# A change to a kernel

A Trainium2 kernel in raw Bass. Each change is traced through the code before it is run; then its result is given, and at the end why.

## The inputs

From the reference program:

~~~python
D_MODEL = 2048
BATCH = 1
SEQ = 256
DEPTH = 2
EPS = 1e-6
LRU_HEADS = 12
LRU_HEAD_DIM = 128
LRU_WIDTH = LRU_HEADS * LRU_HEAD_DIM
CONV_WIDTH = 4
LRU_C = 8.0
DIL_PATTERNS = ((128, 1), (512, 4), (2048, 16))
N_DIL = 3
ATT_HEADS_PER_GROUP = 4
ATT_HEAD_DIM = 128
ATT_HEADS = N_DIL * ATT_HEADS_PER_GROUP
ATT_WIDTH = ATT_HEADS * ATT_HEAD_DIM
ATT_OUT = ATT_HEADS_PER_GROUP * ATT_HEAD_DIM
EVEN_SIZES = (LRU_WIDTH, LRU_WIDTH, ATT_WIDTH, ATT_WIDTH, ATT_WIDTH, ATT_OUT)
EVEN_IN = 2 * LRU_WIDTH + 3 * ATT_WIDTH + ATT_OUT
EVEN_OUT = LRU_WIDTH + ATT_OUT
GLA_HEADS = 4
GLA_DK = 128
GLA_DV = 256
GLA_KW = GLA_HEADS * GLA_DK
GLA_VW = GLA_HEADS * GLA_DV
GLA_RANK = 16
GLA_TAU = 16.0
GLA_CHUNK = 64
SG_GROUPS = 4
SG_GROUP_DIM = 256
SG_WIDTH = SG_GROUPS * SG_GROUP_DIM
SG_CHUNK = 128
ODD_SIZES = (GLA_KW, GLA_KW, GLA_VW, GLA_RANK, GLA_VW, SG_WIDTH, SG_WIDTH, SG_WIDTH)
ODD_IN = 2 * GLA_KW + 2 * GLA_VW + GLA_RANK + 3 * SG_WIDTH
ODD_OUT = GLA_VW + SG_WIDTH
def setup_inputs(seed=0):
    out = dict(first_inputs(seed))
    for name, value in second_inputs(seed + 1).items():
        if name != "x":
            out[name + "_2"] = value
    return out
def setup_inputs(seed=0):
    import zlib
    import numpy as np
    out = dict(_drawn_inputs(seed))
    spreads = {}
    factors = {'hgrn_norm_g_2': 8.0, 'gdn_norm_g_2': 8.0, 'nsa_cmp_pos_2': 6.089}
    for name, (base, spread) in spreads.items():
        noise = np.random.default_rng([zlib.crc32(name.encode()), seed]).standard_normal(out[name].shape)
        drawn = base * np.exp(spread * noise) if base else spread * noise
        out[name] = __import__('jax').numpy.asarray(drawn.astype(out[name].dtype))
    for name, factor in factors.items():
        out[name] = (out[name] * factor).astype(out[name].dtype)
    return out
~~~

## The kernel

This version passes the check below. Parts that the changes do not touch are left out, as marked.

~~~python
from contextlib import ExitStack
import numpy as np
import concourse.bass as bass
from concourse import mybir
F32 = mybir.dt.float32
F32R = mybir.dt.float32r
I32 = mybir.dt.int32
ALU = mybir.AluOpType
ACT = mybir.ActivationFunctionType
AX = mybir.AxisListType
MUL, ADD, SUB, MAX, MIN = ALU.mult, ALU.add, ALU.subtract, ALU.max, ALU.min
D = 2048
EPS = 1e-6
SQ = 128.0 ** -0.5
NRAW = 3
# ... lines 16 to 22 stand in the diff
C_ID = 0
C_ZERO = 128
# ... lines 25 to 34 left out
COL_AT = {}
# ... lines 36 to 71 left out
def bc(ap, shape):
    return ap.to_broadcast(shape)
# ... lines 74 to 142 left out
        self.sq = sb("sq", [128, 512])
        self.rb = sb("rb", [128, 256])
        self.banks = [ctx.enter_context(nc.psum_tensor(f"ps{i}", [128, 512], F32))[:, :] for i in range(8)]
        self.ident = self.cst[:, C_ID:C_ID + 128]
        self.tri = self.cst[:, C_TRI:C_TRI + 128]
        self.one = self.cst[:, C_ONE:C_ONE + 128]
# ... lines 149 to 163 left out
        at, _ = COL_AT[name]
        return self.col[:, at + i:at + i + n]
    def lev(self, level):
        return self.cst[:, C_LEV + level * 128:C_LEV + (level + 1) * 128]
    def cell(self, n, *key):
        if key not in self.cells:
            self.cells[key] = self.st_n
            self.st_n += n
            assert self.st_n <= 768
        at = self.cells[key]
        return self.st[:, at:at + n]
# ... lines 175 to 181 left out
        self.l1_gb = sb("gb", [128, 4, 256])
# ... lines 183 to 196 left out
        self.l2_gd = sb("gd", [128, 2, 1024])
        self.l2_ee = sb("e", [128, 2, 1024])
        self.l2_at = sb("at", [128, 1024])
        self.l2_ac = sb("ac", [128, 512])
        self.l2_hn = sb("hn", [128, 1024])
# ... lines 202 to 208 left out
        at = [0]
        def take(n):
            o = at[0]
            at[0] += n
            assert at[0] <= 20864, at
            return ar[:, o:o + n]
        self.l3_gn = take(256)
        self.l3_sm = take(128)[:, 0:96].rearrange("p (a n) -> p a n", a=2)
        oall = take(4096)
        self.l3_o = [oall[:, i * 1024:(i + 1) * 1024].rearrange("p (a n) -> p a n", a=2) for i in range(4)]
# ... lines 219 to 221 left out
        self.l3_vb = take(1024).rearrange("p (a n) -> p a n", a=2)
        self.l3_kb = take(1024)
        self.l3_dt = take(1536)
        self.l3_lt = take(1536)
        self.l3_at = take(1536)
        self.l3_tm = take(1024)
        self.l3_tt = take(1024)
# ... lines 229 to 232 left out
        at[0] = base
        self.l3_k, e1, e2, self.l3_ha = (take(1024) for _ in range(4))
        self.l3_hc = take(512)
        self.l3_e = [e1, e2, take(1024)]
        at[0] = base + 8704
        qfv = [zm[:, 0:3072], take(3072)]
        self.l3_q, self.l3_f = ([qfv[g][:, i * 1024:(i + 1) * 1024] for g in range(2)] for i in range(2))
        self.l3_v = [qfv[g][:, 2048:3072].rearrange("p (a n) -> p a n", a=2) for g in range(2)]
        self.l3_m = zm.rearrange("p (a n) -> p a n", a=2)
        self.l3_ho = self.l3_k.rearrange("p (a n) -> p a n", a=2)
# ... lines 243 to 252 left out
        self.l4_kw = sb("kw", [128, 4, 256])
# ... lines 254 to 276 left out
        self.rate = (1, 1)
# ... lines 278 to 280 left out
    def wait_ge(self, *event):
        if event not in self.k.value:
            assert not self.k.counted, event
            return
        name, n = self.k.value[event]
        if self.seen.get(name, 0) < n:
            self.seen[name] = n
            self.e.wait_ge(self.k.sem(name), n)
    def up(self, name, *key, frees=()):
        self.last = self.k.add(name, 1, key)
        for b in frees:
            self.k.value["free", b.i, b.n] = self.last
        return self.k.sem(self.last[0]), 1
# ... lines 294 to 304 left out
    def bank(self, *key):
        return self.k.banks[key]
    def bg(self, gen, rate=(1, 1)):
        self.bgs.append(gen)
        self.rate = rate
# ... lines 310 to 338 left out
    def proj(self, n_tiles):
        for _ in range(2 * n_tiles):
            self.ahead()
            self.used += 1
            self.tick()
# ... lines 344 to 376 left out
        for i, (tt, n0, n1) in enumerate(((0, 0, 2), (0, 2, 4), (1, 0, 2), (1, 2, 3), (1, 3, 4))):
# ... lines 378 to 385 left out
        self.e.tensor_tensor(m.cell(n, "rs", *key), m.cell(n, "var", *key), m.cst[:, C_HALF:C_HALF + n],
                             ALU.pow).then_inc(*self.up("rstd", *key))
# ... lines 388 to 391 left out
    def headnorm(self, nh, tag):
        for tt in range(2):
            self.rsqrt(nh, tag, tt)
# ... lines 395 to 411 left out
        for tt in range(2):
# ... lines 413 to 418 left out
        L4 = m.l3_lt.rearrange("p (h b t) -> p h b t", h=4, b=3)
# ... lines 420 to 470 left out
class Scalar(Lane):
# ... lines 472 to 490 left out
        acc = m.cell(8, "ss", norm)[:, 4 * tt + nb:4 * tt + nb + 1]
# ... lines 492 to 502 left out
        for tt in range(2):
# ... lines 504 to 509 left out
        for nb in range(4):
# ... lines 511 to 533 left out
        for _ in range(6):
# ... lines 535 to 550 left out
        for nb in range(4):
# ... lines 552 to 563 left out
    def boundary(self, tag, part, nbs, src, root, norm=None, name=None):
        sq = lambda nb, tt: self.square(root, tt, nb, src[:, tt, nb * 512:(nb + 1) * 512], "out", tag, part, nb, tt)
        self.ahead()
        self.feed()
        for nb in nbs:
# ... lines 569 to 571 left out
        for nb in nbs[:-1]:
# ... lines 573 to 584 left out
    def turn(self, tag, c0, nch, read):
        m, e = self.m, self.e
        for c in range(0, nch, 2):
            self.wait_ge("turn", tag, c)
            self.wait_ge(*read(c))
            b = self.bank("turn", tag, c)
            e.activation(m.xhi[:, c0 + c:c0 + c + 2, :], halves(b.t), ACT.Copy).then_inc(*self.up("turn_hi", tag, c))
            yield
    def to_lhs(self, tag, src, c, n, *events):
        m = self.m
# ... lines 595 to 606 stand in the diff
            self.proj(len(ks))
            ns = slice(nb * 512, (nb + 1) * 512)
            for tt in range(2):
                xs = (m.x if dst is None else dst)[:, tt, ns]
                if dst is not None and first:
                    self.wait_ge("acc", tag, part, nb)
                    b = self.bank("acc", tag, part, nb, tt)
                    e.activation(xs, b.t, ACT.Copy).then_inc(*self.up("evicted", tag, nb, tt, frees=[b]))
                if last:
                    self.square(norm, tt, nb, xs, "out", tag, part, nb, tt)
    def headnorm(self, tag, o, nh, dv, sq, *events):
        n = nh * dv
        for tt in range(2):
            for event in events:
                self.wait_ge(*event)
            out = sq[tt] if isinstance(sq, list) else sq[:, tt * n:(tt + 1) * n]
            self.e.activation(out, o[:, tt, :], ACT.Square).then_inc(*self.up("hn_sq", tag, tt))
            yield
# ... lines 625 to 638 stand in the diff
                        b = self.bank("da_mm", tag, 8, g)
# ... lines 640 to 645 stand in the diff
                yield
                self.wait_ge("da_o", tag, tt, g)
                b = self.bank("da_o", tag, tt, g)
                e.activation(o[:, tt, g * dv:(g + per) * dv], b.t, ACT.Copy).then_inc(
                    *self.up("da_out", tag, tt, g, frees=[b]))
    def ln_set(self):
        self.e.preload_act_table_set(LNEXP)
# ... lines 653 to 663 left out
        for nb in range(3):
# ... lines 665 to 670 left out
        e.activation(s1, s1, ACT.Exp, scale=-1.0).then_inc(*self.up("lam_exp"))
# ... lines 672 to 675 left out
        self.rate = R1[1]
        self.sigmoids(1, m.l1_gb, "l1_gb")
        for nb in range(3):
# ... lines 679 to 685 left out
        for nb in range(6):
# ... lines 687 to 698 left out
        for nb in range(n):
# ... lines 700 to 785 left out
        for nb in range(2):
# ... lines 787 to 796 left out
        self.rate = (1, 1)
# ... lines 798 to 807 left out
    def tokens(self, tag, dst, last=False):
        for nb in range(2):
# ... lines 810 to 819 left out
        o, Ac = m.l2_ee, m.l2_ac
# ... lines 821 to 833 left out
        for tt in range(2):
# ... lines 835 to 847 left out
        e.activation(ab, ab, ACT.Exp, scale=-1.0).then_inc(*self.up("gla_exp"))
# ... lines 849 to 858 left out
        for tt in range(2):
# ... lines 860 to 864 left out
        for tt in range(2):
            self.wait_ge("evicted", "l2_vd", 1, 1)
            e.activation(m.l2_vd[:, tt, :], m.l2_vd[:, tt, :], ACT.Gelu_apprx_tanh).then_inc(*self.up("l2_gelu_v", tt))
        for tt in range(2):
# ... lines 869 to 881 left out
        for tt in range(2):
            self.wait_ge("evicted", "l2_u", 1, 1)
            e.activation(m.l2_u[:, tt, :], m.l2_u[:, tt, :], ACT.Gelu_apprx_tanh).then_inc(*self.up("l2_gelu_u", tt))
        for tt in range(2):
# ... lines 886 to 888 left out
        for tt in range(2):
# ... lines 890 to 892 left out
    def layer3(self):
# ... lines 894 to 897 left out
        for H in range(2):
# ... lines 899 to 909 left out
            self.bg(self.gdn(H), R3[0] if H == 0 else (1, 1))
            if H:
# ... lines 912 to 936 stand in the diff
        self.ends("l3")
# ... lines 938 to 941 left out
    def block_tokens(self, dst, tag, nb, z=None):
        self.proj(4)
        while z is not None and ("z", z) not in self.f:
            self.step()
        self.wait_ge("scale_x2")
# ... lines 947 to 953 stand in the diff
            dst = m.l3_qk[:, 4 * part:4 * part + 4, :] if part < 2 else m.l3_vt
            for c0 in (0, 2):
                for ch in (c0, c0 + 1):
# ... lines 957 to 961 left out
                    e.activation(dst[:, ch, :], m.l3_z[:, part * 4 + ch, 0:256], ACT.Copy,
                                 scale=m.c("gdn_conv", part * 8 + H * 4 + ch)).then_inc(*self.up("conv0", H, part, ch))
# ... lines 964 to 967 left out
    def gdn(self, H):
        m, e = self.m, self.e
        qk, sm, DT, AT, Tm, U = m.l3_qk, m.l3_sm, m.l3_dt, m.l3_at, m.l3_tm, m.l3_mx
        if H:
            yield from self.conv(1)
        for part in range(3):
            self.wait_ge("conv", H, part, 3, 3)
# ... lines 975 to 984 stand in the diff
            self.wait_ge("small_T")
            b = self.bank("small_T")
            e.activation(bsv, b.t[:, 0:128].rearrange("p (a n) -> p a n", a=2)[:, :, 0:16], ACT.Copy).then_inc(
                *self.up("small", 0, frees=[b]))
            self.sq_turned = ("small_T",)
            self.ln_set()
# ... lines 991 to 1009 stand in the diff
                dst = DT[:, (g % 3) * 512:(g % 3) * 512 + 512]
# ... lines 1011 to 1052 left out
        e.activation(U[:, 512:1024], b.t, ACT.Copy).then_inc(*self.up("gd_u", H, 1, frees=[b]))
        self.f.add("mid")
        yield
        for tt in range(2):
# ... lines 1057 to 1067 stand in the diff
        yield
        self.ln_set()
        self.wait_ge("hg", g, "floor")
# ... lines 1071 to 1083 stand in the diff
            self.proj(4)
            if tag == "l4_vs":
                self.wait_all("f0")
                self.wait_ge("rstd", "x4")
# ... lines 1088 to 1108 left out
        self.rate = R4[1]
# ... lines 1110 to 1178 left out
        for tt in range(2):
# ... lines 1180 to 1191 left out
        for half, blocks in enumerate((range(0, 6), range(6, 11))):
# ... lines 1193 to 1234 left out
class Vector(Lane):
# ... lines 1236 to 1242 left out
    def mean_root(self, n, scale, *key):
        m = self.m
        self.wait_ge("sum", *key)
        self.e.tensor_scalar(m.cell(n, "var", *key), m.cell(n, "sum", *key), scale, EPS, MUL, ADD).then_inc(
            *self.up("var", *key))
# ... lines 1248 to 1250 left out
        self.e.tensor_reduce(m.cell(2, "sum", norm), m.cell(8, "ss", norm).rearrange("p (a n) -> p a n", a=2), AX.X,
                             ADD).then_inc(*self.up("sum", norm))
# ... lines 1253 to 1265 left out
        for tt in range(2):
# ... lines 1267 to 1315 left out
        for _ in range(6):
# ... lines 1317 to 1338 left out
        e.tensor_tensor(s, r, m.cell(2, "rs", "x2"), MUL).then_inc(*self.up("scale_x2"))
# ... lines 1340 to 1370 left out
        self.e.tensor_reduce(m.cell(1, "sum", norm, tt), m.cell(8, "ss", norm)[:, 4 * tt:4 * tt + 4], AX.X, ADD).then_inc(
            *self.up("sum", norm, tt))
        self.mean_root(1, 1.0 / D, norm, tt)
    def boundary(self, tag, part, nbs, src, root, gpost, loaded, out, norm=None, name=None):
        self.ahead()
        self.feed()
        for nb in nbs:
            self.add(src, tag, part, nb, 0, "acc0")
        for nb in nbs[:-1]:
            self.gain(src, nb, 0, root, gpost, loaded)
        self.root(root, 0)
        for nb in nbs[:-1]:
# ... lines 1383 to 1407 left out
        for nb in nbs:
# ... lines 1409 to 1412 left out
        for nb, tt in ((2, 1), (3, 0), (3, 1)):
            self.post(src, root, out, nb, tt)
        self.used += 4
    def evict(self, out, tag, nb, q, scale=None):
        m = self.m
        self.wait_ge("acc", tag, nb)
        b = self.bank("acc", tag, nb, q)
        o = out if len(out.shape) == 3 else halves(out)
        r = bc(m.rb[:, :].unsqueeze(1), [128, 2, 256])
        if scale is None:
            t = self.e.tensor_tensor(o, halves(b.t), r, MUL)
        else:
            t = self.e.scalar_tensor_tensor(out=o, in0=halves(b.t), scalar=scale, in1=r, op0=MUL, op1=MUL)
        t.then_inc(*self.up("scaled", tag, nb, q, frees=[b]))
# ... lines 1427 to 1430 left out
    def turn(self, tag, c0, nch):
        m = self.m
        for c in range(0, nch, 2):
            self.wait_ge("turn_hi", tag, c)
            b = self.bank("turn", tag, c)
            s = slice(c0 + c, c0 + c + 2)
            self.e.tensor_tensor(m.xlo[:, s, :], halves(b.t), m.xhi[:, s, :].bitcast(F32), SUB).then_inc(
                *self.up("turn_lo", tag, c, frees=[b]))
            yield
# ... lines 1440 to 1444 left out
    def add(self, dst, tag, part, nb, tt, event="acc"):
# ... lines 1446 to 1449 left out
    def out_part(self, tag, part, ks, dst=None, last=False, first=True, norm=None, gpost=None, loaded=None, held=False):
        for nb in range(2 if held else 4):
# ... lines 1452 to 1469 left out
        self.e.scalar_tensor_tensor(out=xs, in0=src[:, tt, ns], scalar=m.cell(1, "rs", norm, tt), in1=xs, op0=MUL,
                                    op1=ADD).then_inc(*self.up("x_post", tag, nb, tt))
    def headnorm(self, tag, o, nh, dv, gb, gate, sq, *events):
        m, e = self.m, self.e
        n = nh * dv
        for tt in range(2):
            s = sq[tt] if isinstance(sq, list) else sq[:, tt * n:(tt + 1) * n]
            self.wait_ge("hn_sq", tag, tt)
            e.tensor_reduce(m.cell(nh, "sum", tag, tt), s.rearrange("p (h e) -> p h e", h=nh), AX.X, ADD).then_inc(
                *self.up("sum", tag, tt))
            self.mean_root(nh, 1.0 / dv, tag, tt)
            yield
        for tt in range(2):
            r = m.cell(nh, "rs", tag, tt)
            oo = o[:, tt, :].rearrange("p (h e) -> p h e", h=nh)
            self.wait_ge("rstd", tag, tt)
            e.tensor_tensor(oo, oo, bc(r.unsqueeze(2), [128, nh, dv]), MUL).then_inc(*self.up("hn", tag, tt, 0))
            if tag == "gla":
                yield
            self.wait_ge("hn", tag, tt, 0)
            for event in events:
                self.wait_ge(*event)
            g = gb if gb.shape[1] == n else bc(gb.unsqueeze(1), [128, nh, dv])
            w = o[:, tt, :] if gb.shape[1] == n else oo
            e.tensor_tensor(w, w, g, MUL).then_inc(*self.up("hn", tag, tt, 1))
            yield
# ... lines 1496 to 1501 stand in the diff
        for event in events:
            self.wait_ge(*event)
        e.memset(At[:, 0:nI * 128], 0.0).then_inc(*self.up("da_zero", tag))
        for now in skew(9, 4):
            for s, it in now:
# ... lines 1507 to 1509 left out
                if s == 0 and it > 1:
                    B, w = r3(b), nh * 256 // (2 * h)
# ... lines 1512 to 1521 left out
                if s == 3 and it == 0:
                    self.wait_ge("da_zero", tag)
                    for g in range(nI // 4):
                        self.wait_ge("da_mm", tag, it, 4 * g)
                        bk = self.bank("da_mm", tag, it, 4 * g)
                        e.copy_predicated(At[:, g * 512:(g + 1) * 512].rearrange("p (i t) -> p i t", i=4),
# ... lines 1528 to 1534 stand in the diff
                    n = 64 // h
                    split = lambda ap: ap.rearrange("p (i m n) -> p i m n", i=nI, n=h)
                    e.copy_predicated(At[:, 0:nI * 128].rearrange("p (i m n) -> p i m n", i=nI, n=2 * h)[:, :, :, h:2 * h],
# ... lines 1538 to 1544 stand in the diff
        gain = lambda c: m.c("ev_norm", c)
# ... lines 1546 to 1558 left out
        for nb in range(3):
# ... lines 1560 to 1575 left out
        self.rate = R1[1]
        self.silu_blocks(1, m.l1_gb, "l1_gb")
        for nb in range(3):
            self.proj(4)
        self.finish()
        for tag, dst, scale in (("l1_q", m.l1_r, SQ), ("l1_k", m.l1_i, None)):
# ... lines 1582 to 1598 left out
        for nb in range(n):
# ... lines 1600 to 1704 left out
        for tag, dst, scale in (("l2_q", m.l2_q, SQ), ("l2_k", m.l2_k, None)):
# ... lines 1706 to 1718 left out
        self.rate = (1, 1)
        for nb in range(4):
# ... lines 1721 to 1733 left out
        b, At, q, k = m.l2_b[:, :], m.l2_at[:, :], m.l2_q[:, :], m.l2_k[:, :]
# ... lines 1735 to 1741 left out
        B = pairs(b, 64)
# ... lines 1743 to 1786 left out
        b, at = m.l2_b, m.l2_at
# ... lines 1788 to 1816 left out
        vd, vt, W, u, gd = m.l2_vd, m.l2_vt, m.l2_w, m.l2_u, m.l2_gd
# ... lines 1818 to 1820 left out
        for tt in range(2):
# ... lines 1822 to 1831 left out
        for tt in range(2):
            z = vd[:, tt, :].rearrange("p (g e) -> p g e", g=4)
            self.wait_ge("gate_sq", tt)
            e.tensor_reduce(m.cell(4, "sum", "gate", tt), vt[:, tt, :].rearrange("p (g e) -> p g e", g=4), AX.X,
                            ADD).then_inc(*self.up("sum", "gate", tt))
# ... lines 1837 to 1839 left out
            e.tensor_tensor(z, z, bc(m.cell(4, "rs", "gate", tt).unsqueeze(2), [128, 4, 256]), MUL).then_inc(
                *self.up("gate_v", tt, 0))
# ... lines 1842 to 1869 left out
    def layer3(self):
# ... lines 1871 to 1882 left out
        for H in range(2):
# ... lines 1884 to 1903 left out
            self.bg(self.gdn(H), R3[0] if H == 0 else (1, 1))
            if H:
# ... lines 1906 to 1916 stand in the diff
                        self.wait_ge("conv", 1, i, 3, 3)
# ... lines 1918 to 1936 stand in the diff
        self.bg(self.entry_post("x3", "l3", "norm02"))
        self.ends("l3")
    def conv(self, H, parts=(0, 1, 2)):
        m, e = self.m, self.e
        for part in parts:
            dst = m.l3_qk[:, 4 * part:4 * part + 4, :] if part < 2 else m.l3_vt
            for c0 in (0, 2):
                for j in range(1, 4):
                    for ch in (c0, c0 + 1):
# ... lines 1946 to 1950 left out
                        e.scalar_tensor_tensor(out=d, in0=m.l3_z[:, part * 4 + ch, j:j + 256],
                                               scalar=m.c("gdn_conv", j * 24 + part * 8 + H * 4 + ch), in1=d, op0=MUL,
                                               op1=ADD).then_inc(*self.up("conv", H, part, ch, j))
                    if j == 2:
                        yield
# ... lines 1956 to 1961 stand in the diff
        Tm, Tt = m.l3_tm, m.l3_tt
# ... lines 1963 to 1967 left out
        if H == 0:
            bsv, ld, sp = sm[:, :, 32:48], sm[:, :, 0:8], sm[:, :, 16:24]
            be = sm[:, :, 8:16]
            self.wait_ge("small", 2)
            e.tensor_scalar(be, be, 1.0, None, ADD).then_inc(*self.up("small_v", "one"))
            self.wait_ge("small_v", "one")
            e.reciprocal(be, be).then_inc(*self.up("small_v", "beta"))
            e.tensor_tensor(ld, bsv[:, :, 0:8], bc(m.c("dt_bias", 0, 8).unsqueeze(1), [128, 2, 8]), ADD).then_inc(
                *self.up("small_v", "dt"))
# ... lines 1977 to 1989 stand in the diff
            bk = self.bank("gd_vT", H, hh)
            self.wait_ge("gd_vT", H, hh)
            for i in range(2):
                for tt in range(2):
                    h = hh + i
# ... lines 1995 to 2000 stand in the diff
                    x2 = qk[:, 2 * g:2 * g + 2, :].rearrange("p c n -> p (c n)")
                    self.wait_ge("gd_root", H, g)
                    e.scalar_tensor_tensor(out=x2, in0=x2, scalar=SQ if g < 2 else 1.0,
                                           in1=DT[:, (g % 3) * 512:(g % 3) * 512 + 512], op0=MUL, op1=MUL).then_inc(
# ... lines 2005 to 2032 left out
        for bi in (0, 2):
            e.tensor_tensor(d4[:, :, bi, :], d4[:, :, bi, :], bc(m.tri.unsqueeze(1), [128, 4, 128]), MUL).then_inc(
                *self.up("gd_tri", H, bi))
        self.wait_ge("gd_tri", H, 2)
        for now in skew(8, 2):
            for s, i in now:
                if s == 1:
                    h, w = i % 4, i // 4
                    bk = self.bank("gd_prods", H, i)
# ... lines 2042 to 2057 stand in the diff
            yield
            w = 1 << level
            if level < 6:
# ... lines 2061 to 2064 left out
                e.tensor_tensor(first(Tm, w), first(Tm, w), packed(b.t, w), SUB).then_inc(
# ... lines 2066 to 2068 left out
            e.tensor_tensor(later(Tt, w), later(Tt, w), packed(b.t, w), SUB).then_inc(*self.up("gd_tt", H, level, frees=[b]))
# ... lines 2070 to 2072 left out
        self.wait_ge("gd_lu", H)
        e.tensor_tensor(vb[:, 1, :], vb[:, 1, :], bk.t, SUB).then_inc(*self.up("gd_v1", H, frees=[bk]))
# ... lines 2075 to 2091 stand in the diff
        for h in range(4):
            s = slice(h * 256, (h + 1) * 256)
            hh = g * 4 + h
            e.tensor_scalar(f[:, s], f[:, s], oml[:, hh:hh + 1], lb[:, hh:hh + 1], MUL, ADD).then_inc(
                *self.up("hg", g, "f", h))
        yield
        self.wait_ge("hg", g, "f", 3)
        self.wait_ge("end", "act", before)
        self.wait_ge("end", "pe", before)
        e.tensor_scalar(K, f, -1.0, 1.0, MUL, ADD).then_inc(*self.up("hg", g, "k"))
        e.tensor_scalar(At, f, 2.0 ** -63, None, MAX).then_inc(*self.up("hg", g, "floor"))
        self.wait_ge("scaled", "l3_q", g, 1)
        e.tensor_tensor(later(m.l3_e[0], 1), later(m.l3_q[g], 1), later(f, 1), MUL).then_inc(*self.up("da_mul", tag, 1))
        yield
        self.wait_ge("hg_ln", g)
        self.wait_ge("da_mul", tag, 1)
        self.wait_ge("hg", g, "k")
        for h in range(4):
            s = slice(h * 256, (h + 1) * 256)
            e.tensor_tensor_scan(f[:, s], At[:, s], At[:, s], 0.0, ADD, ALU.bypass).then_inc(*self.up("hg", g, "cum", h))
# ... lines 2112 to 2122 stand in the diff
        for i, (tag, dst) in enumerate((("l4_kc", m.l4_kc), ("l4_vc", m.l4_vc), ("l4_ks", m.l4_ks), ("l4_kw", m.l4_kw))):
            self.proj(4)
# ... lines 2125 to 2278 left out
class Tensor(Lane):
# ... lines 2280 to 2283 left out
    def take(self, ring, *key):
        i = self.turns[ring] % 4 + (0 if ring == "acc" else 4)
        self.turns[ring] += 1
        b = Bank(i, self.uses[i], self.m.banks[i])
        self.uses[i] += 1
        self.k.banks[key] = b
        if b.n:
            self.wait_ge("free", i, b.n - 1)
        return b
    def mm(self, out, l, r, start=True, stop=True):
        return self.e.matmul(out, l, r, start=start, stop=stop, skip_group_check=True)
# ... lines 2295 to 2407 left out
        def turn(piece):
            if piece == 2:
                self.entry_tile(norm, tag, 0, (2, 3))
            if piece == 3:
                self.entry_tile(norm, tag, 1, range(4))
# ... lines 2413 to 2466 left out
    def turn(self, tag, src, nch, *event):
        m = self.m
        for c in range(0, nch, 2):
            b = self.take("ps", "turn", tag, c)
            self.wait_ge(*event)
            for i in range(2):
                for tt in range(2):
                    t = self.e.transpose(b.t[:, i * 256 + tt * 128:i * 256 + tt * 128 + 128],
                                         src[:, tt, (c + i) * 128:(c + i + 1) * 128], m.ident)
            t.then_inc(*self.up("turn", tag, c))
            yield
# ... lines 2478 to 2493 left out
    def decay_attention(self, tag, q, k, v, nh, dv, E, At, Ac, v_in, *events):
        nI = nh * 2
        for now in skew(9, 4):
            for s, it in now:
# ... lines 2498 to 2506 left out
                if 0 < it < 8:
# ... lines 2508 to 2511 left out
                    t.then_inc(*self.up("da_mm", tag, it, 0))
                    continue
                for g in range(0, nI if it < 8 else nh, 4):
# ... lines 2515 to 2517 left out
                        t = self.mm(bk.t[:, i * 128:(i + 1) * 128], inst(l, x), inst(r, y), start=i == 0)
# ... lines 2519 to 2525 stand in the diff
            for g in range(0, nh, per):
                bk = self.take("ps", "da_o", tag, tt, g)
# ... lines 2528 to 2535 left out
    def layer1(self):
# ... lines 2537 to 2542 left out
        block = lambda tag, nb, i, mode: self.project((tag, nb), "ev_in", range(i * 4, i * 4 + 4), mode, x)
# ... lines 2544 to 2720 left out
    def layer3(self):
        m = self.m
        x = self.normed("x2")
        block = lambda tag, nb, i, mode: self.project((tag, nb), "ab_in", range(i * 4, i * 4 + 4), mode, x)
        for H in range(2):
# ... lines 2726 to 2734 left out
            self.bg(self.gdn(H), R3[0] if H == 0 else (1, 1))
            if H:
# ... lines 2737 to 2762 stand in the diff
        self.ends("l3")
# ... lines 2764 to 2770 left out
    def gdn(self, H):
        m, tr = self.m, self.e.transpose
        qk, sm, LT, AT, kb, vb, Mx, Tm, Tt = (m.l3_qk, m.l3_sm, m.l3_lt, m.l3_at, m.l3_kb, m.l3_vb, m.l3_mx, m.l3_tm,
                                              m.l3_tt)
        hs = lambda h: slice(h * 128, (h + 1) * 128)
# ... lines 2776 to 2779 left out
        yield
# ... lines 2781 to 2792 stand in the diff
            for i in range(2):
                for tt in range(2):
# ... lines 2795 to 2800 stand in the diff
                if s == 1:
                    bk = self.take("ps", "gd_ss", H, g)
                    self.wait_ge("gd_sq", H, g)
                    self.mm(bk.t, m.one, m.l3_dt[:, (g % 3) * 512:(g % 3) * 512 + 512]).then_inc(*self.up("gd_ss", H, g))
# ... lines 2805 to 2899 left out
    def hgrn(self, g):
        m = self.m
        for i in range(3):
            yield
        yield from self.decay_attention(f"hg{g}", m.l3_q[g], m.l3_k, m.l3_v[g], 4, 128, m.l3_e, m.l3_ha, m.l3_hc,
                                        ("evicted", "l3_v", g, 1), ("scaled", "l3_q", g, 1), ("hg", g, "cum", 3))
        yield
# ... lines 2907 to 2912 stand in the diff
        block = lambda tag, nb, i, mode, head=None: self.project((tag, nb), "nsa_in", range(i * 4, i * 4 + 4), mode, x,
# ... lines 2914 to 3046 left out
def schedule():
# ... lines 3048 to 3051 left out
    def blocks(name, bs):
        for b in bs:
            tiles(name, range(4 * b, 4 * b + 4))
    def small(name, n):
# ... lines 3056 to 3060 left out
    for part in ("1", "2", "3", "f0", "4", "f1"):
# ... lines 3062 to 3064 left out
        if part == "2":
            blocks("od_in", [0, 1])
            small("od_alr", 16)
            blocks("od_in", [2, 3, 8, 9, 4, 5, 6, 7, 10, 11])
            outs("od_out", [[0, 1], [2, 3]])
# ... lines 3070 to 3076 stand in the diff
            small("nsa_small", 48)
            blocks("nsa_in", [0, 1, 2, 3])
# ... lines 3079 to 3086 left out
def build(nc, a, out):
    with ExitStack() as ctx:
# ... lines 3089 to 3095 left out
        block = ctx.enter_context(nc.Block())
# ... lines 3097 to 3171 left out
~~~

## The check

Each version is built for the chip and then run in the instruction-level simulator with its race detector on. The run must end, and the outputs must be finite and agree with the reference within bounds. A version can fail by a data race, a semaphore race, a deadlock, NaN or inf, wrong values, a read of memory that it has not written, or a refusal by the build. The simulator fills memory that was never written with NaN and refuses most reads of bytes that still belong to an earlier tile.

## Change 1, to the kernel above

~~~diff
--- before.py
+++ after.py
@@ -16,7 +16,7 @@
 NSPLIT = 5
 R1 = ((1, 2), (1, 1), (1, 1))
 R4 = ((7, 5), (4, 3))
-R3 = ((5, 3), (4, 3), (6, 5))
+R3 = ((5, 3), (7, 4), (1, 1), (6, 5))
 TILE = 2048
 HALF = 1024
 LNEXP = "natural_log_exp_and_others"
@@ -595,12 +595,12 @@
         for event in events:
             self.wait_ge(*event)
         self.e.activation(m.xhi[:, c:c + n, :], src, ACT.Copy).then_inc(*self.up("lhs_hi", tag, c))
-    def evict(self, out, tag, nb, q, scale=None):
+    def evict(self, out, tag, nb, q, scale=None, func=ACT.Copy):
         self.wait_ge("acc", tag, nb)
         b = self.bank("acc", tag, nb, q)
         src = halves(b.t) if len(out.shape) == 3 else b.t
         kw = {} if scale is None else {"scale": scale}
-        self.e.activation(out, src, ACT.Copy, **kw).then_inc(*self.up("evicted", tag, nb, q, frees=[b]))
+        self.e.activation(out, src, func, **kw).then_inc(*self.up("evicted", tag, nb, q, frees=[b]))
     def out_part(self, tag, part, ks, dst=None, last=False, first=True, norm=None, held=False):
         m, e = self.m, self.e
         for nb in range(2 if held else 4):
@@ -625,14 +625,25 @@
         for tt in range(2):
             yield
             yield
-    def decay_attention(self, tag, o, nh, dv, E, Ac):
+    def decay_attention(self, tag, o, nh, dv, E, At, Ac):
         e = self.e
+        At3 = At.rearrange("p (i t) -> p i t", t=128)
         for now in skew(9, 4):
             for s, it in now:
                 if s == 0 and it > 1:
                     X = E[(it - 1) % 3]
                     self.wait_ge("da_diff", tag, it)
                     e.activation(X, X, ACT.Exp).then_inc(*self.up("da_exp", tag, it))
+                if s == 3 and it in (6, 7):
+                    self.wait_ge("da_mm", tag, it, 0)
+                    self.wait_ge(*(("da_put", tag, 5, 0) if it == 6 else ("da_block", tag, 6, 1)))
+                    b = self.bank("da_mm", tag, it, 0)
+                    src = b.t.rearrange("p (i t) -> p i t", t=64)
+                    h = 1 << (it - 1)
+                    for j in range(64 // h):
+                        ps = slice(2 * h * j, 2 * h * j + h)
+                        e.activation(At3[ps, :, 2 * h * j + h:2 * h * j + 2 * h], src[ps, :, j * h:(j + 1) * h],
+                                     ACT.Copy).then_inc(*self.up("da_block", tag, it, j, frees=[b] if it + j == 7 else ()))
                 if s == 3 and it == 8:
                     for g in range(nh // 4):
                         self.wait_ge("da_mm", tag, 8, g)
@@ -640,6 +651,8 @@
                         e.activation(Ac[:, g * 512:(g + 1) * 512], b.t, ACT.Copy).then_inc(
                             *self.up("da_cross", tag, g, frees=[b]))
             yield
+        yield
+        yield
         per = 512 // dv
         for tt in range(2):
             for g in range(0, nh, per):
@@ -912,25 +925,26 @@
                 self.f -= {("z", part) for part in range(3)}
         for g in range(2):
             if g:
+                self.block_tokens(m.l3_o[1], "l3_g", 1)
                 while "mid" not in self.f:
                     self.step()
+                self.rate = R3[2]
                 self.wait_ge("gd_o", 1, 1)
             self.block_rows(0 if g == 0 else None)
+            if g == 0:
+                self.rate = R3[1]
             self.block_rows(1 if g == 0 else None)
-            self.rate = R3[1]
             self.block_tokens(m.l3_v[g], "l3_v", g, 2 if g == 0 else None)
-            self.block_tokens(m.l3_o[g], "l3_g", g)
             if g == 0:
+                self.block_tokens(m.l3_o[0], "l3_g", 0)
                 self.bg(self.hgrn(0), R3[1])
         self.finish()
         for g in (2, 3, 0):
-            for _ in self.turn(f"l3_o{g}", 4 * g, 4, lambda c: ("acc", "l3_g", 1)):
+            for _ in self.turn(f"l3_o{g}", 4 * g, 4, lambda c: ("acc", "l3_v", 1)):
                 pass
-        self.bg(self.hgrn(1), R3[2])
+        self.bg(self.hgrn(1), R3[3])
         self.out_part("ab_out", 0, [2, 3, 0], dst=m.l3_m)
         self.finish()
-        for _ in self.turn("l3_o1", 4, 4, lambda c: ("acc", "l3_g", 1)):
-            pass
         self.out_part("ab_out", 1, [1], dst=m.l3_m, last=True, first=False, norm="m3", held=True)
         self.boundary("ab_out", 1, (2, 3), m.l3_m, "m3", "x3", "norm02")
         self.bg(self.entry_post("x3", "l3", "norm02"))
@@ -947,7 +961,8 @@
         for tt in range(2):
             if z is not None:
                 self.wait_ge("conv", 1, z, 3, 3)
-            self.evict(dst[:, tt, :], tag, nb, tt, self.m.cell(2, "scale_x2")[:, tt:tt + 1])
+            self.evict(dst[:, tt, :], tag, nb, tt, self.m.cell(2, "scale_x2")[:, tt:tt + 1],
+                       ACT.Silu if tag == "l3_g" else ACT.Copy)
     def conv(self, H, parts=(0, 1, 2)):
         m, e = self.m, self.e
         for part in parts:
@@ -975,10 +990,6 @@
         e.activation(qk, qk, ACT.Silu).then_inc(*self.up("gd_silu", H, 0))
         yield
         e.activation(m.l3_vt, m.l3_vt, ACT.Silu).then_inc(*self.up("gd_silu", H, 1))
-        o = m.l3_o[2 + H]
-        for tt in range(2):
-            self.wait_ge("evicted", "l3_g", 2 + H, 1)
-            e.activation(o[:, tt, :], o[:, tt, :], ACT.Silu).then_inc(*self.up("gd_gate", H, tt))
         yield
         if H == 0:
             bsv = sm[:, :, 32:48]
@@ -991,19 +1002,21 @@
             e.activation(m.cell(8, "ea"), m.c("a_log", 0, 8), ACT.Exp).then_inc(*self.up("small", 1))
             self.wait_ge("small", 0)
             e.activation(sm[:, :, 8:16], bsv[:, :, 8:16], ACT.Exp, scale=-1.0).then_inc(*self.up("small", 2))
+            yield
             self.wait_ge("small_v", "abs")
             e.activation(sm[:, :, 16:24], sm[:, :, 16:24], ACT.Exp, scale=-1.0).then_inc(*self.up("small", 3))
             self.wait_ge("small", 3)
             e.activation(sm[:, :, 16:24], sm[:, :, 16:24], ACT.Ln, bias=1.0).then_inc(*self.up("small", 4))
-            yield
+        else:
+            self.ln_set()
+        for hh in range(0, 4, 2):
+            yield
+        if H == 0:
             yield
             self.wait_ge("small_sum")
             b = self.bank("small_sum")
             e.activation(sm[:, :, 24:32], b.t[:, 0:16].rearrange("p (a n) -> p a n", a=2), ACT.Copy).then_inc(
                 *self.up("small", 5, frees=[b]))
-        else:
-            self.ln_set()
-        for hh in range(0, 4, 2):
             yield
         for now in skew(4, 3):
             for s, g in now:
@@ -1057,11 +1070,11 @@
             self.wait_ge("gd_o", H, tt)
             b = self.bank("gd_o", H, tt)
             e.activation(m.l3_vb[:, tt, :], b.t, ACT.Copy).then_inc(*self.up("gd_out", H, tt, frees=[b]))
-        yield from self.headnorm(f"gd{H}", m.l3_vb, 4, 128, DT, ("gd_out", H, 1), ("l_gn",))
+        yield from self.headnorm(f"gd{H}", m.l3_vb, 4, 128, DT, ("gd_out", H, 1))
         self.ends(f"gd{H}")
     def hgrn(self, g):
         m, e = self.m, self.e
-        f, At, o = m.l3_f[g], m.l3_ha, m.l3_o[g]
+        f, At = m.l3_f[g], m.l3_ha
         before = "gd1" if g == 0 else "hg0"
         self.wait_ge("scaled", "l3_f", g, 1)
         e.activation(f, f, ACT.Sigmoid).then_inc(*self.up("hg_sig", g))
@@ -1071,13 +1084,12 @@
         e.activation(At, At, ACT.Ln).then_inc(*self.up("hg_ln", g))
         yield
         yield
-        yield from self.decay_attention(f"hg{g}", m.l3_ho, 4, 128, m.l3_e, m.l3_hc)
-        for tt in range(2):
-            self.wait_ge("evicted", "l3_g", g, 1)
-            e.activation(o[:, tt, :], o[:, tt, :], ACT.Silu).then_inc(*self.up("hg_gate", g, tt))
-        yield
-        yield from self.headnorm(f"hg{g}", m.l3_ho, 4, 128, m.l3_e[0], ("da_out", f"hg{g}", 1, 0), ("l_gn",))
+        yield from self.decay_attention(f"hg{g}", m.l3_ho, 4, 128, m.l3_e, At, m.l3_hc)
+        yield
+        yield from self.headnorm(f"hg{g}", m.l3_ho, 4, 128, m.l3_e[0], ("da_out", f"hg{g}", 1, 0))
         self.ends(f"hg{g}")
+        if g:
+            yield from self.turn("l3_o1", 4, 4, lambda c: ("acc", "l3_v", 1))
     def layer4(self):
         m, e = self.m, self.e
         for tag, dst in (("l4_vs", m.l4_vs), ("l4_vw", m.l4_vw)):
@@ -1496,6 +1508,31 @@
             self.wait_ge("hn", tag, tt, 1)
             e.tensor_tensor(o[:, tt, :], o[:, tt, :], gate[:, tt, :], MUL).then_inc(*self.up("hn", tag, tt, 2))
             yield
+    def gated_norm(self, tag, o, gb, n, sq):
+        m, e = self.m, self.e
+        gate = m.l3_o[n]
+        self.wait_ge("evicted", "l3_g", n, 1)
+        self.wait_ge("l_gn")
+        for tt in range(2):
+            g4 = gate[:, tt, :].rearrange("p (h e) -> p h e", h=4)
+            e.tensor_tensor(g4, g4, bc(gb.unsqueeze(1), [128, 4, 128]), MUL).then_inc(*self.up("hn", tag, tt))
+        for tt in range(2):
+            self.wait_ge("hn_sq", tag, tt)
+            e.tensor_reduce(m.cell(4, "sum", tag, tt), sq[:, tt * 512:(tt + 1) * 512].rearrange("p (h e) -> p h e", h=4),
+                            AX.X, ADD).then_inc(*self.up("sum", tag, tt))
+            self.mean_root(4, 1.0 / 128, tag, tt)
+            yield
+        for tt in range(2):
+            r = m.cell(4, "rs", tag, tt)
+            self.wait_ge("rstd", tag, tt)
+            self.wait_ge("hn", tag, tt)
+            for h in range(4):
+                hs = slice(h * 128, (h + 1) * 128)
+                t = e.scalar_tensor_tensor(out=gate[:, tt, hs], in0=o[:, tt, hs], scalar=r[:, h:h + 1], in1=gate[:, tt, hs],
+                                           op0=MUL, op1=MUL)
+            t.then_inc(*self.up("l3_o", n, tt))
+            yield
+            yield
     def decay_attention(self, tag, q, k, b, nh, E, At, *events):
         m, e = self.m, self.e
         nI = nh * 2
@@ -1528,7 +1565,7 @@
                                           bc(m.ident.bitcast(I32).unsqueeze(1), [128, 4, 128]),
                                           bk.t.rearrange("p (i t) -> p i t", i=4)).then_inc(
                             *self.up("da_put", tag, it, g, frees=[bk]))
-                if s == 3 and 0 < it < 8:
+                if s == 3 and 0 < it < 6:
                     self.wait_ge("da_mm", tag, it, 0)
                     self.wait_ge("da_put", tag, it - 1, 1 if it == 1 else 0)
                     bk = self.bank("da_mm", tag, it, 0)
@@ -1538,7 +1575,7 @@
                                       bc(later(m.lev(it - 1), h).bitcast(I32).unsqueeze(1), [128, nI, n, h]),
                                       split(bk.t)).then_inc(*self.up("da_put", tag, it, 0, frees=[bk]))
             yield
-        for tt in range(2):
+        for i in range(4):
             yield
     def layer1(self):
         m, e = self.m, self.e
@@ -1906,11 +1943,13 @@
                 self.f -= {("z", part) for part in range(3)}
         for g in range(2):
             if g:
+                self.proj(4)
                 while "mid" not in self.f:
                     self.step()
-            for i in range(4):
+                self.rate = R3[2]
+            for i in range(3):
                 self.proj(4)
-                while g == 0 and i < 3 and ("z", i) not in self.f:
+                while g == 0 and ("z", i) not in self.f:
                     self.step()
                 if i < 2:
                     if g == 0:
@@ -1918,19 +1957,18 @@
                     for q in range(2):
                         dst = (m.l3_q, m.l3_f)[i][g]
                         self.evict(dst[:, q * 512:(q + 1) * 512], ("l3_q", "l3_f")[i], g, q)
-                if i == 1:
+                if (g, i) == (0, 0):
                     self.rate = R3[1]
             if g == 0:
+                self.proj(4)
                 self.bg(self.hgrn(0), R3[1])
         self.finish()
         for g in (2, 3, 0):
             for _ in self.turn(f"l3_o{g}", 4 * g, 4):
                 pass
-        self.bg(self.hgrn(1), R3[2])
+        self.bg(self.hgrn(1), R3[3])
         self.out_part("ab_out", 0, [2, 3, 0], dst=m.l3_m)
         self.finish()
-        for _ in self.turn("l3_o1", 4, 4):
-            pass
         self.out_part("ab_out", 1, [1], dst=m.l3_m, last=True, first=False, norm="m3", gpost=m.l3_gpost, loaded="l_gbc3",
                       held=True)
         self.boundary("ab_out", 1, (2, 3), m.l3_m, "m3", m.l3_gpost, "l_gbc3", "l3", "x3", "norm02")
@@ -1956,6 +1994,15 @@
                 if c0:
                     self.f.add(("z", part))
                 yield
+    def start_inverse(self, H, tt):
+        m, e = self.m, self.e
+        L4 = m.l3_lt.rearrange("p (h b t) -> p h b t", h=4, b=3)
+        T = m.l3_tt.rearrange("p (h a t) -> p h a t", h=4, a=2)[:, :, tt, :]
+        self.wait_ge("gd_prod", H, 3)
+        e.tensor_tensor(T, L4[:, :, tt * 2, :], bc(m.lev(0).unsqueeze(1), [128, 4, 128]), MUL).then_inc(
+            *self.up("gd_t0", H, tt, 0))
+        self.wait_ge("gd_t0", H, tt, 0)
+        e.tensor_tensor(T, bc(m.ident.unsqueeze(1), [128, 4, 128]), T, SUB).then_inc(*self.up("gd_t0", H, tt, 1))
     def gdn(self, H):
         m, e = self.m, self.e
         qk, sm, DT, LT, AT, kb, vb, Mx = m.l3_qk, m.l3_sm, m.l3_dt, m.l3_lt, m.l3_at, m.l3_kb, m.l3_vb, m.l3_mx
@@ -1977,13 +2024,6 @@
             self.wait_ge("small_v", "dt")
             e.scalar_tensor_tensor(out=sp, in0=ld, scalar=-1.0, in1=ld, op0=MUL, op1=MAX).then_inc(*self.up("small_v", "abs"))
             yield
-            self.wait_ge("small", 4)
-            e.scalar_tensor_tensor(out=ld, in0=ld, scalar=0.0, in1=sp, op0=MAX, op1=ADD).then_inc(*self.up("small_v", "sp"))
-            self.wait_ge("small_v", "sp")
-            e.tensor_tensor(ld, ld, bc(m.cell(8, "ea").unsqueeze(1), [128, 2, 8]), MUL).then_inc(*self.up("small_v", "mul"))
-            self.wait_ge("small_v", "mul")
-            e.tensor_scalar(ld, ld, -1.0, None, MUL).then_inc(*self.up("small_v", "ld"))
-            yield
         self.wait_ge("small_v", "beta")
         for hh in range(0, 4, 2):
             yield
@@ -1995,6 +2035,15 @@
                     e.tensor_scalar(vb[:, tt, h * 128:(h + 1) * 128], bk.t[:, (i * 2 + tt) * 128:(i * 2 + tt + 1) * 128],
                                     sm[:, tt, 8 + hd + h:9 + hd + h], None, MUL).then_inc(
                         *self.up("gd_vb", H, h, tt, frees=[bk] if i and tt else ()))
+        if H == 0:
+            self.wait_ge("small", 4)
+            e.scalar_tensor_tensor(out=ld, in0=ld, scalar=0.0, in1=sp, op0=MAX, op1=ADD).then_inc(*self.up("small_v", "sp"))
+            self.wait_ge("small_v", "sp")
+            e.tensor_tensor(ld, ld, bc(m.cell(8, "ea").unsqueeze(1), [128, 2, 8]), MUL).then_inc(*self.up("small_v", "mul"))
+            self.wait_ge("small_v", "mul")
+            e.tensor_scalar(ld, ld, -1.0, None, MUL).then_inc(*self.up("small_v", "ld"))
+            yield
+            yield
         for now in skew(4, 3):
             for s, g in now:
                 if s == 2:
@@ -2042,16 +2091,9 @@
                     self.wait_ge("gd_prods", H, i)
                     e.tensor_tensor((LT if w == 0 else AT)[:, h * 384:h * 384 + 384], bk.t[:, 0:384],
                                     DT[:, h * 384:h * 384 + 384], MUL).then_inc(*self.up("gd_prod", H, i, frees=[bk]))
-            yield
-        L4 = LT.rearrange("p (h b t) -> p h b t", h=4, b=3)
-        v4 = lambda ap, tt: ap.rearrange("p (h a t) -> p h a t", h=4, a=2)[:, :, tt, :]
-        self.wait_ge("gd_prod", H, 3)
-        for tt in range(2):
-            e.tensor_tensor(v4(Tt, tt), L4[:, :, tt * 2, :], bc(m.lev(0).unsqueeze(1), [128, 4, 128]), MUL).then_inc(
-                *self.up("gd_t0", H, tt, 0))
-            self.wait_ge("gd_t0", H, tt, 0)
-            e.tensor_tensor(v4(Tt, tt), bc(m.ident.unsqueeze(1), [128, 4, 128]), v4(Tt, tt), SUB).then_inc(
-                *self.up("gd_t0", H, tt, 1))
+                    if i in (4, 6):
+                        self.start_inverse(H, (i - 4) // 2)
+            yield
         yield
         for level in range(1, 7):
             yield
@@ -2075,17 +2117,13 @@
         yield
         self.f.add("mid")
         yield
-        o = m.l3_o[2 + H]
-        yield from self.headnorm(f"gd{H}", vb, 4, 128, m.l3_gn[:, 128:256], o, DT, ("l_gn",))
-        for tt in range(2):
-            self.wait_ge("hn", f"gd{H}", tt, 2)
-            e.tensor_copy(o[:, tt, :], vb[:, tt, :]).then_inc(*self.up("l3_o", 2 + H, tt))
+        yield from self.gated_norm(f"gd{H}", vb, m.l3_gn[:, 128:256], 2 + H, DT)
         self.ends(f"gd{H}")
     def hgrn(self, g):
         m, e = self.m, self.e
         f, At, K = m.l3_f[g], m.l3_ha, m.l3_k
         lb, oml = m.cell(8, "lb_b"), m.cell(8, "lb_o")
-        tag, o, oo = f"hg{g}", m.l3_o[g], m.l3_ho
+        tag = f"hg{g}"
         before = "gd1" if g == 0 else "hg0"
         self.wait_ge("hg_sig", g)
         self.wait_ge("lb", 4)
@@ -2112,11 +2150,10 @@
         yield
         yield from self.decay_attention(tag, m.l3_q[g], K, f, 4, m.l3_e, At, ("hg", g, "cum", 3), ("scaled", "l3_q", g, 1))
         yield
-        yield from self.headnorm(tag, oo, 4, 128, m.l3_gn[:, 0:128], o, m.l3_e[0], ("l_gn",))
-        for tt in range(2):
-            self.wait_ge("hn", tag, tt, 2)
-            e.tensor_copy(o[:, tt, :], oo[:, tt, :]).then_inc(*self.up("l3_o", g, tt))
+        yield from self.gated_norm(tag, m.l3_ho, m.l3_gn[:, 0:128], g, m.l3_e[0])
         self.ends(tag)
+        if g:
+            yield from self.turn("l3_o1", 4, 4)
     def layer4(self):
         m, e = self.m, self.e
         self.proj(4)
@@ -2519,7 +2556,9 @@
                     t.then_inc(*self.up("da_mm", tag, it, g))
             yield
         per = 512 // dv
-        self.wait_ge("da_put", tag, 7, 0)
+        yield
+        yield
+        self.wait_ge("da_block", tag, 7, 0)
         self.wait_ge("da_cross", tag, nh // 4 - 1)
         self.wait_ge(*v_in)
         for tt in range(2):
@@ -2737,26 +2776,27 @@
                 self.f -= {("z", part) for part in range(3)}
         for g in range(2):
             if g:
+                block("l3_g", 1, 7, "A")
                 while "mid" not in self.f:
                     self.step()
-            for i, (tag, at, mode) in enumerate((("l3_q", 0, "B"), ("l3_f", 2, "B"), ("l3_v", 4, "A"), ("l3_g", 6, "A"))):
+                self.rate = R3[2]
+            for i, (tag, at, mode) in enumerate((("l3_q", 0, "B"), ("l3_f", 2, "B"), ("l3_v", 4, "A"))):
                 block(tag, g, at + g, mode)
                 while g == 0 and i < 3 and ("z", i) not in self.f:
                     self.step()
-                if i == 1:
+                if (g, i) == (0, 0):
                     self.rate = R3[1]
             if g == 0:
+                block("l3_g", 0, 6, "A")
                 self.bg(self.hgrn(0), R3[1])
         self.finish()
         for g in (2, 3, 0):
             for _ in self.turn(f"l3_o{g}", m.l3_o[g], 4, "l3_o", g, 1):
                 pass
-        self.bg(self.hgrn(1), R3[2])
+        self.bg(self.hgrn(1), R3[3])
         lhs = lambda k: ("turn_lo", f"l3_o{k // 4}", 2)
         self.out_part("ab_out", 0, "ab_out", [2, 3, 0], lhs)
         self.finish()
-        for _ in self.turn("l3_o1", m.l3_o[1], 4, "l3_o", 1, 1):
-            pass
         self.out_part("ab_out", 1, "ab_out", [1], lhs, held=True)
         self.entry_tile("x3", "l3", 0, (0, 1))
         self.bg(self.entry_post("x3", "l3"))
@@ -2781,12 +2821,6 @@
         if H == 0:
             self.small_first(16, "small_T", "scaled", "l3_small", 0, 0)
             yield
-            bk = self.take("ps", "small_sum")
-            self.wait_ge("small_v", "ld")
-            self.mm(bk.t[:, 0:8], m.tri, sm[:, 0, 0:8])
-            self.mm(bk.t[:, 8:16], m.one, sm[:, 0, 0:8], start=False)
-            self.mm(bk.t[:, 8:16], m.tri, sm[:, 1, 0:8], start=False).then_inc(*self.up("small_sum"))
-            yield
         for hh in range(0, 4, 2):
             bk = self.take("ps", "gd_vT", H, hh)
             self.wait_ge("gd_silu", H, 1)
@@ -2795,6 +2829,14 @@
                     t = tr(bk.t[:, (i * 2 + tt) * 128:(i * 2 + tt + 1) * 128],
                            m.l3_vt[:, hh + i, tt * 128:(tt + 1) * 128], m.ident)
             t.then_inc(*self.up("gd_vT", H, hh))
+            yield
+        if H == 0:
+            yield
+            bk = self.take("ps", "small_sum")
+            self.wait_ge("small_v", "ld")
+            self.mm(bk.t[:, 0:8], m.tri, sm[:, 0, 0:8])
+            self.mm(bk.t[:, 8:16], m.one, sm[:, 0, 0:8], start=False)
+            self.mm(bk.t[:, 8:16], m.tri, sm[:, 1, 0:8], start=False).then_inc(*self.up("small_sum"))
             yield
         for now in skew(4, 3):
             for s, g in now:
@@ -2907,6 +2949,8 @@
         for i in range(6):
             yield
         self.ends(f"hg{g}")
+        if g:
+            yield from self.turn("l3_o1", m.l3_o[1], 4, "l3_o", 1, 1)
     def layer4(self):
         m = self.m
         x = self.normed("x4")
@@ -3070,7 +3114,7 @@
         if part == "3":
             blocks("ab_in", [8, 10, 12, 14])
             small("ab_small", 16)
-            blocks("ab_in", [9, 11, 13, 15, 0, 2, 4, 6, 1, 3, 5, 7])
+            blocks("ab_in", [9, 11, 13, 15, 0, 2, 4, 6, 7, 1, 3, 5])
             outs("ab_out", [[2, 3, 0], [1]])
         if part == "4":
             blocks("nsa_in", [7, 4, 5, 6, 8, 9])
~~~

### Trace

1. Hunks in order.
   - R3 gains a fourth rate.
   - Scalar `evict` takes `func`.
   - Scalar `decay_attention` takes `At` and writes levels 6 and 7 of it from bank `da_mm`, with new event `da_block`, plus two yields.
   - Scalar layer3: block `l3_g` 1 moves ahead of "mid", the turns read `("acc","l3_v",1)`, and the `l3_o1` turn leaves the foreground.
   - `block_tokens` evicts `l3_g` with Silu; the in-place Silus (`gd_gate`, `hg_gate`) go.
   - Scalar gdn: small steps 3 to 5 are re-spaced.
   - Scalar `hgrn` passes `At` and ends with the `l3_o1` turn.
   - Vector: `gated_norm` is new and replaces headnorm plus `tensor_copy` in layer3.
   - Vector `decay_attention` stops at it 5, with four tail yields.
   - Vector layer3, the `ld` chain and `start_inverse` move.
   - Tensor: a `da_block` wait, block order, `small_sum` after `gd_vT`, and the turn inside `hgrn`.
   - Schedule: `ab_in` tail is 0,2,4,6,7,1,3,5.

2. Does the weight order match the PE order? Tensor g=0: `at + g` gives 0, 2, 4, then `block("l3_g", 0, 6, "A")`. For g=1: 7, then 1, 3, 5. The schedule line lists exactly that. Scalar evicts v0, g0, g1, and v1 in that order; Vector evicts q0, f0, then q1, f1, with `proj(4)` standing in for g0 and g1. All three set `R3[1]` after the first block, `R3[2]` after "mid" and `R3[3]` at `hgrn(1)`. The lanes agree.

3. Are xhi and xlo overwritten while x is still being projected? The last block is now `l3_v` 1, and the Scalar turns wait `("acc", "l3_v", 1)`. Vector's `turn_lo` waits `turn_hi`, so it inherits that. A wait on `l3_g` 1 alone would be too early; the changed event names the last block.

4. Silu at eviction: activation computes func(scale*in), so Silu(scale_x2*acc) equals the earlier copy followed by Silu. The scale is a [128,1] operand and the source a PSUM bank with F32 output, both legal for ScalarE. The Trainium skill says a table-set switch costs time, and that loads are normally placed before activations that need them, so the neighbouring `ln_set` does not decide the values.

5. Level writes in `At`. For it=6, h=32: j=0 takes partitions 0:32, columns 32:64, source columns 0:32; j=1 takes partitions 64:96, columns 96:128, source columns 32:64. For it=7, h=64: partitions 0:64, columns 64:128, source 0:64. The bank viewed with t=64 has 8 instances, matching `split` with nI=8. `tri` is used as lhsT for a cumulative sum, so rows are sources and columns targets; the rectangles are whole blocks of earlier row and later column. The contents of `lev` are not printed, but its pairing with `later` fits this. Starts 0 and 64 are aligned.

6. Is `At` ordered? Vector's `da_put` 0 to 5 chain through `("da_put", tag, it - 1, ...)`, and `da_put` 0 waits `("da_zero", tag)` for the memset. Scalar it=6 waits `da_put` 5 0; it=7 follows on the same engine to a disjoint rectangle and waits `da_block` 6 1. PE waits `("da_block", tag, 7, 0)`, which inherits all of these. Next hgrn: Vector waits `("end","pe",before)` and `("end","act",before)` before touching the buffers. Freeing: `it + j == 7` holds for (6,1) and (7,0), the last reads. Each bank is freed once, after its last reader.

7. Who else calls Scalar `decay_attention` with the old six arguments? The gla lines `o, Ac = m.l2_ee, m.l2_ac` precede left-out code. A shared call there would lack an argument and stop the build. The printed gla side binds `b, At, q, k` and `B = pairs(b, 64)`, and `l2_ee` holds two 1024 slices where this routine rings through `E[(it - 1) % 3]`; that suggests separate code. The deciding lines are left out, so this stays a residual risk.

8. `gated_norm` values: gate becomes gate*gn, then o*rs*gate. Multiplication order differs only in rounding. `("evicted","l3_g",n,1)` and `l_gn` precede the first gate access; `("hn",tag,tt)` guards the same-engine read after write; `rstd` guards `r`. `o` is final because `hn_sq` follows `gd_out` or `da_out`. The pointer scalar is `r[:, h:h+1]`, F32. `t.then_inc` sits on the fourth of four ordered writes; PE's wait on `l3_o` n 1 covers them through Vector's strict FIFO. The square scratch is DT or `l3_e[0]`, both at least 1024 wide. Yields are 2+4=6, matching Scalar's 2+4 and PE's `range(6)`.

9. Deadlock in the small chain, H=0, counting steps from `small_T` as 0. PE: vT0 at 1, vT2 at 2, `small_sum` at 4, skew at 5. Vector: abs at 0, vb0 at 2, vb2 and `ld` at 3, skew at 5. Scalar: small 0 to 2 at 0, 3 and 4 at 1, small 5 at 4, skew at 5. Waits go: abs(0) to small 3(1), small 4(1) to `ld`(3), `ld`(3) to `small_sum`(4), that to small 5(4). Every producer stands no later than its consumer, so no foreground block falls between. For H=1 all three still reach skew at step 2. `sp` and `ld` are bound under the same H==0 guard. No cycle.

10. `start_inverse` at i=4 needs `gd_prod` 3, already issued by Vector two turns earlier; i=6 does tt=1. `L4[:, :, tt * 2, :]` is the same slice as before, and the second op waits `gd_t0` tt 0. The AT products it is mixed with write a different buffer. Closed.

11. `l3_g` 1 is evicted before the foreground `("gd_o", 1, 1)` wait. It writes `l3_o[1]`, columns 1024:2048 of `oall`, a take separate from the gdn buffers; the `("gd_o", 1, 1)` wait still precedes `l3_v[1]`.

12. The `l3_o1` turn in the background: it writes xhi and xlo chunks 4 to 7 while `out_part` 0 reads groups 2, 3, 0, that is chunks 8 to 15 and 0 to 3. Part 1 starts after `finish()` on each lane and PE's lhs waits `turn_lo`. PE waits `("l3_o",1,1)`. Tail yields in `decay_attention` are Scalar 2+2, Vector 4, and PE two added as well, so the lanes stay aligned.

13. Removed events: `gd_gate`, `hg_gate`, `da_put` 6 and 7, `hn` tt 0 to 2 for layer3. No printed line still waits on them; the GPSIMD lane's left-out lines cannot be checked.

14. Weighing: no printed line yields a race, a cycle or a wrong value. The riskiest new access is Scalar writing `At` beside Vector, closed by the wait on `da_put` 5 0 and PE's wait on `da_block` 7 0. The remaining doubt is the left-out gla call. The forecast is a pass.

Verdict before the run: it passes the check (chance of passing: 73 in 100).

### Result

The version passed the check. It also gave the right result on a Trainium2 chip.

## Why change 1 passed

A near version deadlocked:

~~~text
DeadlockException: Deadlock detected!
simulate(): machine quiescent with 11 timeline(s) still parked — deadlock:
  Core 0: DVE waits for ACT, ACT waits for PE, PE waits for DVE.
  Core 0: DVE is stuck at I-26184 (CopyPredicated, kernel.py:1805): da_put (Sem140) is 2 and must be >= 5. ACT I-22098 (Activation, kernel.py:646) would add 1, but comes 614 instructions after I-21068, where ACT is stuck; 19 more instructions would add to it.
  Core 0: ACT is stuck at I-21068 (Activation, kernel.py:846): da_mm (Sem108) is 4 and must be >= 5. PE I-4576 (Matmult, kernel.py:2332) would add 1, but comes 4 instructions after I-4572, where PE is stuck; 20 more instructions would add to it.
[cut]
~~~

From that version to this one:

~~~diff
--- before.py
+++ after.py
@@ -637,5 +637,5 @@
                 if s == 3 and it in (6, 7):
                     self.wait_ge("da_mm", tag, it, 0)
-                    self.wait_ge("da_put", tag, it - 1, 0)
+                    self.wait_ge(*(("da_put", tag, 5, 0) if it == 6 else ("da_block", tag, 6, 1)))
                     b = self.bank("da_mm", tag, it, 0)
                     src = b.t.rearrange("p (i t) -> p i t", t=64)
@@ -643,7 +643,6 @@
                     for j in range(64 // h):
                         ps = slice(2 * h * j, 2 * h * j + h)
-                        up = self.up("da_put", tag, it, 0, frees=[b]) if j == 64 // h - 1 else self.up("da_part", tag)
                         e.activation(At3[ps, :, 2 * h * j + h:2 * h * j + 2 * h], src[ps, :, j * h:(j + 1) * h],
-                                     ACT.Copy).then_inc(*up)
+                                     ACT.Copy).then_inc(*self.up("da_block", tag, it, j, frees=[b] if it + j == 7 else ()))
                 if s == 3 and it == 8:
                     for g in range(nh // 4):
@@ -2560,5 +2559,5 @@
         yield
         yield
-        self.wait_ge("da_put", tag, 7, 0)
+        self.wait_ge("da_block", tag, 7, 0)
         self.wait_ge("da_cross", tag, nh // 4 - 1)
         self.wait_ge(*v_in)
~~~

The riskiest place is the completion count for levels 6 and 7 of `At`, now written by ScalarE while VectorE writes levels 0 to 5. From the printed code, `up` passes the first name and the rest of the key, but no engine, to `self.k.add(name, 1, key)`, and `wait_ge` waits on `self.k.sem(name)` for a recorded count. The body of `add` is not printed, but the message agrees that one name is one counter, however many engines increment it: ACT would add to the `da_put` (Sem140) that DVE waits on.

In the near version ScalarE's `self.up("da_put", tag, it, 0, frees=[b])` shared VectorE's `da_put`. The message shows the effect: DVE is stuck with `da_put` at 2, needing 5, and one missing increment is ACT I-22098, 614 instructions after I-21068, where ACT is stuck. ACT waits for `da_mm` from PE, and PE waits for DVE. Likely ScalarE's four increments (levels 6 and 7, two `hgrn` calls) were numbered ahead of VectorE's, so VectorE's first counted as 5; the numbering code is not printed, nor are lines 846 and 1805 where ACT and DVE are stuck, which lie outside `decay_attention`.

This version gives ScalarE its own name: `self.up("da_block", tag, it, j, ...)`. Level 6 still waits on VectorE through `("da_put", tag, 5, 0)`, level 7 on `("da_block", tag, 6, 1)`, and TensorE on `("da_block", tag, 7, 0)`. In the printed lines each counter then follows one engine's program order. The chip run also gave the right result.

The trace in hindsight. Step 6 decided it: its chain through `da_put` 5 0, `da_block` 6 1 and `da_block` 7 0 is right, and so is its count 6+1 and 7+0. It never asked whether `da_put` and `da_block` are separate counters with one incrementing engine each, the fact the near version turns on. Step 10's "two turns earlier" is unsupported: `skew` is not printed, and only that index 3 precedes 4 is needed. Step 7 (the gla call) and step 13 (GPSIMD waits) rested on left-out lines, and step 5's `lev` shape on a guess; the pass settles these. Step 9's recount holds, though the lanes' common starting point is left out.

To carry over. When a change moves part of a producer's work to another engine in a kernel that counts events per name, check that each name is still incremented by one engine only, and that every wait on the moved part uses the new name.
